# A change to a kernel

A Trainium2 kernel in raw Bass. Each change is traced through the code before it is run; then its result is given, and at the end why.

## The inputs

From the reference program:

~~~python
D_MODEL = 1024
BATCH = 1
SEQ = 2048
DEPTH = 1
DEC_BATCH = 8
DEC_SEQ = 1
PAST_LEN = 2048
PAGE_SIZE = 128
N_HEADS = 8
QK_NOPE = 128
QK_ROPE = 64
V_DIM = 128
Q_RANK = 256
KV_RANK = 128
ATT_WIDTH = N_HEADS * V_DIM
SOFTMAX_SCALE = (QK_NOPE + QK_ROPE) ** -0.5
ROPE_BASE = 10000.0
Q_BLOCK = 128
NEG_INF = -1e30
POOL_WINDOWS = (2, 4, 8, 16)
N_POOL_GROUPS = 4
POOL_GROUP_DIM = 128
POOL_WIDTH = N_POOL_GROUPS * POOL_GROUP_DIM
POOL_HIST = 15
EPS = 1e-6
OFF_KV = Q_RANK
OFF_KR = OFF_KV + KV_RANK
OFF_ZA = OFF_KR + QK_ROPE
OFF_UP = OFF_ZA + ATT_WIDTH
OFF_ZP = OFF_UP + POOL_WIDTH
OFF_GA = OFF_ZP + POOL_WIDTH
OFF_GP = OFF_GA + D_MODEL
IN_COLS = OFF_GP + D_MODEL
SPLIT_POINTS = (OFF_KV, OFF_KR, OFF_ZA, OFF_UP, OFF_ZP, OFF_GA, OFF_GP)
kernel_name = "mla_pool_gated_hybrid_step"
_drawn_inputs = setup_inputs
def setup_inputs(seed: int = 0) -> dict:
    key = jax.random.key(seed)
    ks = jax.random.split(key, 24)
    n_pages = PAST_LEN // PAGE_SIZE
    n_used = DEC_BATCH * n_pages
    n_phys = n_used + n_used // 4
    def nrm(k, shape, scale):
        return jax.random.normal(k, shape, dtype=jnp.float32) * scale
    def gain(k, shape):
        return 1.0 + 0.05 * jax.random.normal(k, shape, dtype=jnp.float32)
    page_table = jax.random.permutation(ks[0], n_phys)[:n_used].reshape(DEC_BATCH, n_pages).astype(jnp.int32)
    return {
        "x_prompt": nrm(ks[1], (BATCH, SEQ, D_MODEL), 1.0),
        "x_sample": nrm(ks[2], (DEC_BATCH, DEC_SEQ, D_MODEL), 1.0),
        "cache_ckv": nrm(ks[3], (DEPTH, n_phys, PAGE_SIZE, KV_RANK), 1.0),
        "cache_krope": nrm(ks[4], (DEPTH, n_phys, PAGE_SIZE, QK_ROPE), 1.0),
        "state_pool": nrm(ks[5], (DEPTH, DEC_BATCH, POOL_HIST, POOL_WIDTH), 1.0),
        "page_table": page_table,
        "g_pre": gain(ks[6], (DEPTH, D_MODEL)),
        "w_in": nrm(ks[7], (DEPTH, D_MODEL, IN_COLS), D_MODEL ** -0.5),
        "g_q": gain(ks[8], (DEPTH, Q_RANK)),
        "w_uq": nrm(ks[9], (DEPTH, Q_RANK, N_HEADS * (QK_NOPE + QK_ROPE)), Q_RANK ** -0.5),
        "g_kv": gain(ks[10], (DEPTH, KV_RANK)),
        "w_uk": nrm(ks[11], (DEPTH, KV_RANK, N_HEADS, QK_NOPE), KV_RANK ** -0.5),
        "w_uv": nrm(ks[12], (DEPTH, KV_RANK, N_HEADS, V_DIM), KV_RANK ** -0.5),
        "w_o_att": nrm(ks[13], (DEPTH, ATT_WIDTH, D_MODEL), ATT_WIDTH ** -0.5),
        "w_pool": nrm(ks[14], (DEPTH, N_POOL_GROUPS, POOL_GROUP_DIM, POOL_GROUP_DIM), POOL_GROUP_DIM ** -0.5),
        "pool_scale": gain(ks[15], (DEPTH, POOL_WIDTH)),
        "w_o_pool": nrm(ks[16], (DEPTH, POOL_WIDTH, D_MODEL), POOL_WIDTH ** -0.5),
        "w_out": nrm(ks[17], (DEPTH, D_MODEL, D_MODEL), D_MODEL ** -0.5),
        "g_final": gain(ks[18], (D_MODEL,)),
    }
def setup_inputs(seed=0):
    import zlib
    import numpy as np
    out = dict(_drawn_inputs(seed))
    spreads = {}
    factors = {'cache_ckv': 5.279, 'cache_krope': 8.0, 'g_q': 8.0, 'pool_scale': 4.223}
    for name, (base, spread) in spreads.items():
        noise = np.random.default_rng([zlib.crc32(name.encode()), seed]).standard_normal(out[name].shape)
        drawn = base * np.exp(spread * noise) if base else spread * noise
        out[name] = __import__('jax').numpy.asarray(drawn.astype(out[name].dtype))
    for name, factor in factors.items():
        out[name] = (out[name] * factor).astype(out[name].dtype)
    return out
~~~

## The kernel

This version passes the check below. Parts that the changes do not touch are left out, as marked.

~~~python
import math
from contextlib import ExitStack
import numpy as np
import concourse.bass as bass
from concourse import mybir
f32 = mybir.dt.float32
f32r = mybir.dt.float32r
i32 = mybir.dt.int32
ALU = mybir.AluOpType
ACT = mybir.ActivationFunctionType
AX = mybir.AxisListType
P = 128
D = 1024
# ... lines 14 to 32 left out
PT = SEQ // P
# ... lines 34 to 49 left out
NGRP = NH // HG
# ... lines 51 to 58 left out
HD = KD // 2
NAP, HA = 4, 258
TA = 2 * HA
TOKA = NAP * TA
LAST = SEQ - (NAP - 1) * TA
# ... lines 64 to 69 stand in the diff
    if not isinstance(value, int) or value > 0:
        e.wait_ge(sem, value)
def wait_all(e, known, count, *waits):
# ... lines 73 to 109 left out
    parts, at = [], 0
# ... lines 111 to 135 left out
def project(nc, io, keep, block):
    with ExitStack() as ctx:
        def sb(name, shape, dt=f32):
            return ctx.enter_context(nc.sbuf_tensor("a_" + name, shape, dt))
        def sem(name):
            return ctx.enter_context(nc.semaphore("a_" + name))
# ... lines 142 to 279 left out
        def _(pool):
# ... lines 281 to 296 left out
            for i in range(1, LAST_STEP + 1):
# ... lines 298 to 309 left out
                if i <= NT:
# ... lines 311 to 322 left out
                    pool.tensor_tensor(norm[:, K0 + H2:K0 + ROPE], kcos[:, H2:ROPE], ksin[:, 0:H2],
                                       ALU.add).then_inc(kro_ok, 1)
# ... lines 325 to 411 left out
        def _(dve):
            def tokens(n):
                slot, width = n % 2, NARROW if n == 0 else P
                source = xt_first if n == 0 else xt[:, slot, :, :]
# ... lines 416 to 577 left out
QUERY = 5 * 16
# ... lines 579 to 628 left out
def attend_orders():
    units = PT * NGRP
# ... lines 631 to 660 left out
    def needs(step):
# ... lines 662 to 681 left out
        if kind == "Q":
            out, before = [], slot_before(u)
# ... lines 684 to 737 left out
def attend(nc, io, keep, early, block):
    with ExitStack() as ctx:
        def sb(name, shape, dt=f32):
            return ctx.enter_context(nc.sbuf_tensor("b_" + name, shape, dt))
        def sem(name):
            return ctx.enter_context(nc.semaphore("b_" + name))
# ... lines 744 to 764 left out
        t_ok, pt_hi, pt_ok, v_ok, ol_ok = sem("t_ok"), sem("pt_hi"), sem("pt_ok"), sem("v_ok"), sem("ol_ok")
        o_out = keep["o_out"]
        quarters = [nc.alloc_sbuf_tensor_at(f"b_quarters{n}", [P, 4, UNIT], f32,
                                            offset=keep["rows_at"] + n * 4 * UNIT * 4) for n in range(2)]
        sums = [nc.alloc_sbuf_tensor_at(f"b_sums{n}", [P, 4, UNIT], f32,
                                        offset=keep["rows_at"] + (2 + n) * 4 * UNIT * 4) for n in range(2)]
        added, pair_io = sem("added"), [sem("pair_io0"), sem("pair_io1")]
# ... lines 772 to 777 left out
        units = PT * NGRP
# ... lines 779 to 793 left out
        def _(sp):
# ... lines 795 to 825 left out
                store(u)
            def load_quarters(n):
                if n == 0:
# ... lines 829 to 851 stand in the diff
            pool.memset(q[:, :, :, :], 0.0).then_inc(q_zero, 1)
            pool.memset(qd[:, :, :, :], 0.0).then_inc(q_zero, 1)
            def add_quarters(n):
                pool.wait_ge(q_ok, n + FIRST_SUMS + 2)
# ... lines 856 to 873 stand in the diff
            pool.wait_ge(rows_ok, 1)
            for sequence in range(EARLY_N):
                fetch_latents(pool, io, rows, sequence, early["cn"][sequence], early["cache_in"][sequence])
                if sequence < EARLY_R:
                    fetch_rotary(pool, io, rows, sequence, early["rn"][sequence], early["cache_in"][sequence])
            pool.wait_ge(t_ok, last_turn(units - 2))
# ... lines 880 to 885 left out
        def _(act):
            turned_stored(act)
            for step in orders["ACT"]:
# ... lines 889 to 892 left out
                if kind == "Q":
                    before = slot_before(u)
                    if before >= 0:
                        act.wait_ge(s_ok, number["S", before, HG - 1, chunks(before) - 1] + 1)
# ... lines 897 to 908 left out
                elif kind == "H":
                    n = number["T", u, step[2]]
                    act.wait_ge(t_ok, n + 1)
# ... lines 912 to 920 left out
        def _(dve):
            turned_stored(dve)
            def decode_queries():
                dve.wait_ge(pages_in, 32)
                dve.scalar_tensor_tensor(rows[:, :], pages[:, :], PAGE // RUN, run[:, :], ALU.mult,
                                         ALU.add).then_inc(rows_ok, 1)
# ... lines 927 to 930 left out
            for step in orders["DVE"]:
# ... lines 932 to 934 left out
                if kind == "C":
# ... lines 936 to 941 left out
                    if u >= SMALL and c == 0:
                        dve.wait_ge(t_ok, last_turn(u - 2))
# ... lines 944 to 963 left out
                elif kind == "I":
# ... lines 965 to 968 left out
                    if parts(u) == 2:
                        whole = both[:, spare:spare + 1]
                        dve.tensor_tensor(whole, total[:, at, 0:1], total[:, at, 1:2], ALU.add).then_inc(sum_ok, 1)
# ... lines 972 to 984 left out
        def _(pe):
            assert orders["PE"][0:NS] == [("S", 0, h, 0) for h in range(NS)]
            for step in orders["PE"][NS:]:
# ... lines 988 to 997 left out
                elif step[0] == "T":
# ... lines 999 to 1006 left out
                    mm.then_inc(t_ok, 1)
# ... lines 1008 to 1051 left out
SLOTS = slot_order()
SLOT = {step: s for s, step in enumerate(SLOTS)}
# ... lines 1054 to 1058 left out
A_BANK, B_BANK, C_BANK = (4, 0), (1, 2), 3
# ... lines 1060 to 1067 left out
def merge_ahead(nc, ctx, keep, early):
    def sem(name):
        return ctx.enter_context(nc.semaphore("d_" + name))
    ahead = {name: sem(name) for name in ("h_hi", "h_ok", "t_ok", "w_hi", "w_ok", "olat_out", "unit_ok")}
# ... lines 1072 to 1076 left out
    def at(first, name, shape, dt=f32):
        return nc.alloc_sbuf_tensor_at("d_" + name, shape, dt, offset=first)
# ... lines 1079 to 1087 left out
    for n, (t_at, two_at, one_at) in enumerate(((at_t[0], upper, rotary), (at_t[1], after_t, high))):
# ... lines 1089 to 1109 left out
def unit_high(act, ahead, s):
    act.wait_ge(ahead["w_in"][s % WS], (QUERY if s % WS < 4 else 0) + 16 * (s // WS + 1))
# ... lines 1112 to 1116 left out
def load_h(sp, io, ahead, q):
# ... lines 1118 to 1120 left out
    for half in range(2):
        sp.dma_start(ahead["hf"][q % 2][:, half, :], io["ht"][:, HD * half + i, c * TA:c * TA + TA]
                     ).then_inc(ahead["h_in"][q % 2], 16)
def h_sums(pool, ahead, q):
    hf, tt, t_ok = ahead["hf"][q % 2], ahead["tt"], ahead["t_ok"]
    pool.wait_ge(ahead["h_in"][q % 2], QUERY + 32 * (q // 2 + 1))
# ... lines 1127 to 1129 left out
    pool.tensor_tensor(tt[:, 0, :], hf[:, 0, right], hf[:, 0, left], ALU.subtract).then_inc(t_ok, 1)
    pool.tensor_tensor(tt[:, 2, :], hf[:, 1, right], hf[:, 0, right], ALU.subtract).then_inc(t_ok, 1)
    pool.wait_ge(t_ok, 4 * q + 1)
    pool.tensor_tensor(tt[:, 1, :], hf[:, 1, right], tt[:, 0, :], ALU.subtract).then_inc(t_ok, 1)
    pool.wait_ge(t_ok, 4 * q + 3)
    pool.tensor_tensor(tt[:, 3, :], hf[:, 1, left], tt[:, 1, :], ALU.subtract).then_inc(t_ok, 1)
def h_parts(ahead, q, part):
    one, two, sums = ahead["operands"][q // HD % 2]
# ... lines 1138 to 1142 left out
def h_high(act, ahead, q, members=(0, 1, 2)):
    high, exact = h_parts(ahead, q, 0), h_exact(ahead, q)
    for n in members:
        if n == 0:
            act.wait_ge(ahead["h_in"][q % 2], QUERY + 32 * (q // 2 + 1))
        if n == 2:
            act.wait_ge(ahead["t_ok"], 4 * q + 4)
# ... lines 1150 to 1155 left out
def product(pe, ahead, s):
    g, p = SLOTS[s]
    one, two, sums = ahead["operands"][g // PAIRS % 2]
# ... lines 1159 to 1163 left out
def early_decode(nc, ctx):
    def sb(name, shape, dt=f32):
        return ctx.enter_context(nc.sbuf_tensor("e_" + name, shape, dt))
# ... lines 1167 to 1178 left out
    at = bass.IndirectOffsetOnAxis(ap=rows[:, sequence:sequence + 1], axis=0)
    pool.indirect_dma_start(cn[:, :, :].rearrange("p t r -> p (t r)"), None, io["cache_ckv"], at).then_inc(cache_in, 16)
def fetch_rotary(pool, io, rows, sequence, rn, cache_in):
    at = bass.IndirectOffsetOnAxis(ap=rows[:, sequence:sequence + 1], axis=0)
    pool.indirect_dma_start(rn[:, :, :].rearrange("p t r -> p (t r)"), None, io["cache_krope"],
                            at).then_inc(cache_in, 16)
def decode(nc, io, keep, early, ahead):
    with ExitStack() as ctx:
        def sb(name, shape, dt=f32):
            return ctx.enter_context(nc.sbuf_tensor("c_" + name, shape, dt))
        def sem(name):
            return ctx.enter_context(nc.semaphore("c_" + name))
# ... lines 1191 to 1227 left out
        w_ok, h_ok, unit_ok = ahead["w_ok"], ahead["h_ok"], ahead["unit_ok"]
# ... lines 1229 to 1351 left out
        def _(pe):
# ... lines 1353 to 1430 left out
            product(pe, ahead, 0).then_inc(unit_ok, 1)
# ... lines 1432 to 1436 left out
RAW_ORDER = (18, 19, 20, 21, 22, 23, 24, 25, 26, 27)
GROUPS_C, TAIL_C = 8, 2056 - 2048
TWO, HALF = 2 * P, D // 2
# ... lines 1440 to 1447 left out
MOVED = (("w_quarters", 0), ("w_quarters", 2), ("w_moved", 1), ("w_moved", 0), ("w_moved", 2), ("w_moved", 3),
# ... lines 1449 to 1451 left out
NMOVED = HD * len(MOVED)
# ... lines 1453 to 1456 left out
def value_slot(c, step):
    if c == 0:
        return SLOT[UV_FIRST + step, 5]
    return unit_slot(c - 1, UV_AT + step)
def merge(nc, io, keep, ahead):
    with ExitStack() as ctx:
        def at(first, name, shape, dt=f32):
            return nc.alloc_sbuf_tensor_at("d_" + name, shape, dt, offset=first)
        def sem(name):
            return ctx.enter_context(nc.semaphore("d_" + name))
# ... lines 1467 to 1501 left out
        t_at, two_at, one_at = where["t"], where["two"], where["one"]
        gat = at(t_at[0], "gat", [P, 2, NH, T], f32r)
# ... lines 1504 to 1513 left out
        saf_at = [t_at[0] + 8 * NH * T + n * token_row for n in range(4)]
        saf_at += [zsp_at + 8 * NG * T] + [where["hf"] + (4 + n) * token_row for n in range(3)]
        saf = [at(first, f"saf{n}", [P, T]) for n, first in enumerate(saf_at)]
        piece, chunk_at = 4 * HALF, 8 * HALF
        wide_at = [t_at[1] + n * chunk_at for n in range(3 * HD)] + [where["scores"] + n * chunk_at for n in range(HD)]
        ws_at, free_at = where["low_end"], one_at[1]
        over_at = where["pool"] + 2 * 4 * 7 * P
# ... lines 1521 to 1528 stand in the diff
        assert len(RAW_ORDER) * piece <= 8 * NH * T
        gfin = at(where["gap"], "gfin", [P, D])
        after = two_at[0] - 1312
# ... lines 1532 to 1536 left out
        kept = [[[at(kept_at[2 * i + a], f"kept0_{i}_{a}", [P, 7, P], f32r) for a in range(2)] for i in range(HD)],
                [[at(t_at[0] + (2 * i + a) * 3584, f"kept1_{i}_{a}", [P, 7, P], f32r) for a in range(2)]
                 for i in range(HD)]]
        y = [[at(y0_at + n * 4 * D, f"y0_{n}", [P, D]) for n in range(2)],
             [at(y1_at, "y1_0", [P, D]), at(t_at[0] + 8 * 3584, "y1_1", [P, D])]]
        assert y0_at + 8 * D <= const + 576 and t_at[0] + 8 * 3584 + 4 * D <= t_at[1]
        u2c, p1c = at(u2c_at, "u2c", [P, HALF]), at(p1c_at, "p1c", [P, HALF])
# ... lines 1544 to 1551 left out
        w_in, w_hi, w_ok, unit_ok = ahead["w_in"], ahead["w_hi"], ahead["w_ok"], ahead["unit_ok"]
        h_in, h_ok = ahead["h_in"], ahead["h_ok"]
        evicted, added, sig_ok, mul_ok = sem("evicted"), sem("added"), sem("sig_ok"), sem("mul_ok")
# ... lines 1555 to 1561 left out
        ol_in, zs_in = keep["q_in"][0:2], keep["o_out"]
        OL_BASE, ZS_BASE = QUERY * (PT * NGRP // 2 - 3), 16 * PT * NGRP // 2
        ol_hi, ol_ok, uv_ok, gated_ok, gated_hi, gated_lo = (
# ... lines 1565 to 1571 stand in the diff
        moved_in = [gp_out, sem("moved_in1")]
        raw_in = moved_in[0]
        MOVED_BASE = (GP_BASE + 16 * NG * NAP, 0)
        RAW_BASE = MOVED_BASE[0] + 16 * 9
        NG_ALL = NAP * PAIRS
        kind_of = lambda g: TILE_PAIRS[g % PAIRS][0][0]
# ... lines 1578 to 1585 left out
        pool_at = lambda g: g // PAIRS * NG + g % PAIRS
        pool_groups = [g for g in range(NG_ALL) if g % PAIRS < NG]
# ... lines 1588 to 1592 left out
        def first_sum(g):
            if kind_of(g) == "U":
                return u[:, g % PAIRS, HIST:HIST + TA]
# ... lines 1596 to 1607 stand in the diff
                                                                   and step[0] < GROUPS_C)}
        add_join, total = {}, ADD_BASE
        for step in JOIN:
# ... lines 1611 to 1619 left out
        H_STEP = {PAIRS * (c - 1) + 3 + 2 * i: HD * c + i for c in range(1, NAP) for i in range(HD)}
        LOAD_H = {SLOT[g - 1, 5]: q for g, q in H_STEP.items()}
        STORE_SECOND = {SLOT[g, 4] + 5: g for g in range(NG_ALL) if kind_of(g) != "U"}
        STORE_FIRST = {SLOT[g, 3] + 6: g for g in range(NG_ALL) if kind_of(g) != "U"}
        STORE_POOL = {SLOT[g + POOL_MM + 1, 1]: g for g in pool_groups}
# ... lines 1625 to 1628 left out
        VALUE = {value_slot(c, step): (c, step) for c in range(NC) for step in range(NH + 2)}
        LOAD_GP = {SLOT[58, 1]: 0} | {unit_slot(c, 2): c for c in range(1, NC)}
        SPLIT_GP = {SLOT[60, 5]: 0} | {unit_slot(c, 5): c for c in range(1, NC)}
# ... lines 1632 to 1640 stand in the diff
        LOAD_STAGED = {unit_slot(NC - 1, at): i for i, at in enumerate((5, 6, 12, 13))}
# ... lines 1642 to 1648 stand in the diff
        LOAD_WUV, SPLIT_WUV = SLOT[46, 5], SLOT[49, 1]
        staged_row = lambda n: staged[n % (2 if n < HD else 3)]
        pair_of = lambda g, p: g + 2 if p == 3 else g + 1
# ... lines 1652 to 1654 left out
        def _(sp):
            def load_sa(c, n):
                if c or n >= 4:
                    sp.wait_ge(sa_in[n % 4], SA_BASE[n % 4] + 16 * (2 * c + n // 4))
# ... lines 1659 to 1661 left out
            def load_sp(c, n):
                before = 4 * c + n // 2
                wait(sp, sp_in[n % 2], 16 * before)
# ... lines 1665 to 1670 left out
            def load_moved(m):
                source, part = MOVED[m // HD]
                wait(sp, moved_ok, MOVED_OK + m - 1 if m >= 2 else 0)
                sp.dma_start(moved_f[m % 2][:, :], io[source][m % HD, part, :, :]).then_inc(moved_in[m % 2], 16)
            def load_raw(m):
                source, part = MOVED[m // HD]
                sp.dma_start(raw[m][:, :], io[source][m % HD, part, :, :]).then_inc(raw_in, 16)
# ... lines 1678 to 1699 left out
            def first_stored():
                for n in range(4):
                    sp.wait_ge(out_out[n], OUT_BASE[n] + 16 * (OUTS // NAP // 4))
            sp.dma_start(wpl_f[:, :, :], io["w_pool"]).then_inc(const_in, 16)
            sp.dma_start(io["hist_out"], io["hist"][:, 1:HIST, :]).then_inc(y_out, 16)
            for s in range(UNITS):
# ... lines 1706 to 1710 left out
                if s in STORE_SECOND:
                    g = STORE_SECOND[s]
                    c, (kind, n) = g // PAIRS, TILE_PAIRS[g % PAIRS][1]
# ... lines 1714 to 1717 left out
                    to = io["zs" if kind == "ZA" else "sp"]
                    sp.dma_start(to[:, n, c * TA:c * TA + TA], out_slot(g, 2)[:, :]
                                 ).then_inc(out_out[out_number[g, 2] % 4], 16)
                if s in STORE_FIRST:
                    g = STORE_FIRST[s]
                    c, (kind, n) = g // PAIRS, TILE_PAIRS[g % PAIRS][0]
# ... lines 1724 to 1727 left out
                    to = io["zs" if kind == "ZA" else "sa"]
                    sp.dma_start(to[:, n, c * TA:c * TA + TA], out_slot(g, 1)[:, :]
                                 ).then_inc(out_out[out_number[g, 1] % 4], 16)
                if s in STORE_POOL:
                    g = STORE_POOL[s]
                    c, n = g // PAIRS, g % PAIRS
                    sp.wait_ge(gated_p, pool_at(g) + 1)
                    sp.dma_start(io["gp"][:, n, c * TA:c * TA + TA], gpo[:, :]).then_inc(gp_out, 16)
                if s == SLOT[PAIRS * (NAP - 1) + 6, 5]:
                    sp.wait_ge(added, add_count[PAIRS * (NAP - 1) + NG - 1, 3])
                    sp.dma_start(io["u_tail"], u[:, :, LAST:LAST + TAIL]).then_inc(y_out, 16)
                if s == LOAD_WUV:
                    sp.wait_ge(h_ok, 3 * HD * NAP)
# ... lines 1741 to 1744 left out
                if s in LOAD_OL:
# ... lines 1746 to 1748 left out
                    if n == NH + 2:
                        sp.wait_ge(unit_ok, FIRST)
# ... lines 1751 to 1760 left out
                if s in LOAD_GP:
                    c = LOAD_GP[s]
                    if c == 0:
                        sp.wait_ge(y_out, 32)
                        sp.wait_ge(gp_out, GP_BASE + 16 * NG * NAP)
                    wait(sp, gp_lo, c)
                    sp.dma_start(gpf[:, :, :], io["gp"][:, :, c * T:c * T + T]).then_inc(gp_in, 16)
                if s == SLOT[61, 5]:
# ... lines 1769 to 1774 left out
                    load_sa(*LOAD_SA[s])
                if s in LOAD_SP:
                    load_sp(*LOAD_SP[s])
# ... lines 1778 to 1797 stand in the diff
                if s in LOAD_STAGED:
                    load_staged(0, LOAD_STAGED[s])
                if s in LOAD_RAW:
                    if LOAD_RAW[s][0] == 0:
                        sp.wait_ge(unit_ok, tile_slot(NC - 1, KD, 0))
                        sp.wait_ge(moved_ok, MOVED_OK + 18)
                    for n in LOAD_RAW[s]:
                        load_raw(RAW_ORDER[n])
# ... lines 1806 to 1808 left out
            sp.wait_ge(unit_ok, UNITS)
# ... lines 1810 to 1814 left out
            for n, (g, p) in enumerate(JOIN):
                sp.wait_ge(unit_ok, UNITS + n)
# ... lines 1817 to 1828 left out
                if (g, p) == (0, 7):
                    sp.wait_ge(moved_ok, MOVED_OK + NMOVED)
# ... lines 1831 to 1843 left out
        def _(act):
# ... lines 1845 to 1847 left out
            def second_result(g):
                to = sig if kind_of(g) != "GA" else out_slot(g, 2)
# ... lines 1850 to 1854 left out
                act.activation(to[:, 0:HA], bank[A_BANK[g % 2]][:, 0:HA], ACT.Sigmoid)
                act.activation(to[:, HA:TA], c22[g % 2][:, :], ACT.Sigmoid).then_inc(sig_ok, 1)
            def first_result(g):
                to = sig if kind_of(g) != "GA" else out_slot(g, 1)
# ... lines 1859 to 1863 left out
                act.activation(to[:, :], cm[g % 2][:, :], ACT.Sigmoid).then_inc(sig_ok, 1)
            def value_step(c, step):
                if step < NH:
                    h = step
                    act.wait_ge(ol_in[h % 2], OL_BASE + 16 * (c * (NH // 2) + h // 2 + 1))
                    wait(act, uv_ok, c * NH + h - 1)
# ... lines 1870 to 1877 stand in the diff
                act.wait_ge(moved_in[m % 2], MOVED_BASE[m % 2] + 16 * (m // 2 + 1))
                act.activation(moved[m][:, 0, :], moved_f[m % 2][:, :], ACT.Copy).then_inc(moved_hi, 1)
            def high_raw(m):
                act.wait_ge(raw_in, RAW_BASE + 16 * len(RAW_ORDER))
                act.activation(moved[m][:, 0, :], raw[m][:, :], ACT.Copy).then_inc(moved_hi, 1)
            def high_staged(q, i):
# ... lines 1884 to 1891 stand in the diff
                act.wait_ge(added, add_join[q, 3])
                if q >= 2:
                    act.wait_ge(rinv_ok, 3 * (q - 1))
                for t in range(2):
                    for part in range(2):
                        n = 4 * q + 2 * t + part
                        wait(act, ss_ok, n - 2)
                        act.activation(bank[JUNK_BANK[n % 3]][:, :], y[q % 2][t][:, part * HALF:part * HALF + HALF], ACT.Square,
                                       accum_out=stat[:, q % 2, part, t:t + 1]).then_inc(ss_ok, 1)
            for s, (g, p) in enumerate(SLOTS):
                act.wait_ge(unit_ok, s + 1)
# ... lines 1903 to 1941 left out
            for c in range(NC):
                for j, (kind, n) in enumerate(TILES_LAST):
                    for a in range(2):
                        s = tile_slot(c, j, a)
                        act.wait_ge(unit_ok, s + 1)
# ... lines 1947 to 1957 left out
            for n, (g, p) in enumerate(JOIN):
                act.wait_ge(unit_ok, UNITS + n + 1)
# ... lines 1960 to 1972 left out
                for i in JOIN_STAGED.get((g, p), ()):
# ... lines 1974 to 1981 left out
            for part in range(2):
                n = 4 * GROUPS_C + part
                act.wait_ge(ss_ok, n - 2)
                act.activation(bank[JUNK_BANK[n % 3]][0:TAIL_C, :], y_tail[0:TAIL_C, part * HALF:part * HALF + HALF], ACT.Square,
                               accum_out=stat[0:TAIL_C, 0, part, 0:1]).then_inc(ss_ok, 1)
        @block.gpsimd
        def _(pool):
# ... lines 1989 to 1994 left out
            def windows(g):
                n, c = g % PAIRS, g // PAIRS
# ... lines 1997 to 2000 left out
                source, start = u[:, n, :], 0
                for level in range(levels[n]):
                    shift = 1 << level
                    start += shift
                    to = win[level % 2]
                    made = pool.tensor_tensor(to[:, start:HIST + TA], source[:, start:HIST + TA],
                                              source[:, start - shift:HIST + TA - shift], ALU.add)
                    source = to
                    if level < levels[n] - 1 or c in (0, NAP - 1):
# ... lines 2010 to 2012 left out
                if c == 0:
                    if n == 0:
                        pool.wait_ge(const_in, 64)
                    pool.tensor_tensor(source[:, HIST:2 * HIST], source[:, HIST:2 * HIST], head[:, n, :],
                                       ALU.mult).then_inc(sum_ok, 1)
                if c == NAP - 1:
                    if n == 0:
                        pool.wait_ge(const_lo, 2)
                    new = slice(HIST + LAST, HIST + LAST + NDEC)
                    pool.tensor_tensor(source[:, new], hsum[:, n, :], u[:, n, new], ALU.add).then_inc(sum_ok, 1)
# ... lines 2023 to 2039 stand in the diff
                pool.wait_ge(staged_in[n % 2], STAGED_BASE + 48 * (n // 2 + 1))
                pool.tensor_tensor(st[:, 4, :], st[:, 0, :], st[:, 3, :], ALU.add).then_inc(t_ok, 1)
                pool.tensor_tensor(st[:, 6, :], st[:, 1, :], st[:, 0, :], ALU.subtract).then_inc(t_ok, 1)
                pool.wait_ge(t_ok, before + 1)
                pool.tensor_tensor(st[:, 5, :], st[:, 4, :], st[:, 1, :], ALU.subtract).then_inc(t_ok, 1)
                pool.wait_ge(t_ok, before + 3)
                pool.tensor_tensor(st[:, 7, :], st[:, 2, :], st[:, 5, :], ALU.subtract).then_inc(t_ok, 1)
            def rms(rows, r, tiles, squared, before):
                pool.wait_ge(ss_ok, squared)
                pool.tensor_tensor(stat[0:rows, r, 2, 0:tiles], stat[0:rows, r, 0, 0:tiles], stat[0:rows, r, 1, 0:tiles],
                                   ALU.add).then_inc(rinv_ok, 1)
                pool.wait_ge(rinv_ok, before + 1)
                pool.tensor_scalar(stat[0:rows, r, 2, 0:tiles], stat[0:rows, r, 2, 0:tiles], 1.0 / D, EPS, ALU.mult,
                                   ALU.add).then_inc(rinv_ok, 1)
                pool.wait_ge(rinv_ok, before + 2)
                pool.tensor_tensor(stat[0:rows, r, 3, 0:tiles], stat[0:rows, r, 2, 0:tiles],
                                   half_c[0:rows, 0:1].to_broadcast([rows, tiles]), ALU.pow).then_inc(rinv_ok, 1)
# ... lines 2057 to 2064 stand in the diff
                    values_low(0, g - UV_FIRST)
            for c in range(NC):
                if c == NC - 1:
# ... lines 2068 to 2082 left out
        def _(dve):
            dve.memset(u[:, :, 0:HIST], 0.0).then_inc(const_lo, 1)
            def small_low():
                dve.wait_ge(const_in, 64)
                for n, w in enumerate(WINDOWS):
                    sums = dve.tensor_reduce(
                        hsum[:, n, :],
                        hist[:, n, :].rearrange("p (n h) -> p n h", n=NDEC)[:, :, HIST - (w - 1):HIST], AX.X, ALU.add)
                dve.wait_ge(const_hi, 1)
                split(dve, wpl[:, 1, :, :], wpl_f[:, :, :], wpl[:, 0, :, :]).then_inc(const_lo, 1)
            def second_product(g):
                dve.wait_ge(sig_ok, sig_count[g, 2])
                if kind_of(g) == "U":
                    to = zsp[:, g % PAIRS, :]
                else:
                    to = out_slot(g, 2)
                    wait_out(dve, g, 2)
                dve.tensor_tensor(to[:, 0:HA], bank[A_BANK[g % 2]][:, 0:HA], sig[:, 0:HA], ALU.mult)
                dve.tensor_tensor(to[:, HA:TA], c22[g % 2][:, :], sig[:, HA:TA], ALU.mult).then_inc(mul_ok, 1)
# ... lines 2102 to 2119 left out
            def low_moved(m):
                dve.wait_ge(moved_hi, MOVED_HI + m + 1)
                split(dve, moved[m][:, 1, :], moved_f[m % 2][:, :], moved[m][:, 0, :]).then_inc(moved_ok, 1)
            def low_raw(m):
                dve.wait_ge(moved_hi, MOVED_HI + 18 + RAW_ORDER.index(m) + 1)
                split(dve, moved[m][:, 1, :], raw[m][:, :], moved[m][:, 0, :]).then_inc(moved_ok, 1)
# ... lines 2126 to 2130 left out
            def quarter(g, t, part):
                return y[g % 2][t][:, part * HALF:part * HALF + HALF]
# ... lines 2133 to 2139 left out
            for s, (g, p) in enumerate(SLOTS):
                dve.wait_ge(unit_ok, s + 1)
                if p == 2:
                    dve.wait_ge(evicted, evict_count[g, 1])
                    if g % PAIRS == 0:
                        wait(dve, carried, g // PAIRS)
# ... lines 2146 to 2149 left out
                    dve.tensor_tensor(first_sum(g)[:, 0:HA], bank[C_BANK][:, 0:HA], p1[:, :], ALU.add).then_inc(added, 1)
                if p == 3:
                    dve.tensor_tensor(first_sum(g)[:, HA:TA], bank[B_BANK[g % 2]][:, 0:HA], u2[g % 2][:, :],
                                      ALU.add).then_inc(added, 1)
                unit_low(dve, ahead, s + LEAD)
                if p == 7:
                    dve.wait_ge(evicted, evict_count[g, 7])
                    dve.tensor_tensor(c22[g % 2][:, :], bank[B_BANK[g % 2]][:, 0:HA], u3[:, :], ALU.add).then_inc(added, 1)
# ... lines 2158 to 2167 left out
                if p == 1 and g - POOLED in pool_groups:
# ... lines 2169 to 2171 left out
                    dve.scalar_tensor_tensor(pooled[:, :], win[(levels[pg] - 1) % 2][:, HIST:HIST + TA],
                                             1.0 / WINDOWS[pg], u[:, pg, HIST:HIST + TA], ALU.mult,
                                             ALU.subtract).then_inc(pl_f, 1)
# ... lines 2175 to 2194 left out
            for c in range(NC):
                for j, (kind, n) in enumerate(TILES_LAST):
                    for a in range(2):
                        s = tile_slot(c, j, a)
                        dve.wait_ge(unit_ok, s + 1)
                        if kind == "OA" and a == 1:
                            dve.wait_ge(sa_in[n % 4], SA_BASE[n % 4] + 16 * (2 * c + n // 4 + 1))
# ... lines 2202 to 2210 left out
                        if kind == "OP":
                            dve.wait_ge(yp_ok, c * KD + out_n + 1)
                            dve.wait_ge(ya_ok, c * KD + out_n + 1)
                            dve.tensor_tensor(saf[out_n][:, :], saf[out_n][:, :], gate[:, :], ALU.add).then_inc(m_ok, 1)
# ... lines 2215 to 2223 left out
            for n, (g, p) in enumerate(JOIN):
                if (g, p) == (GROUPS_C, 2):
                    scale(GROUPS_C - 1)
                dve.wait_ge(unit_ok, UNITS + n + 1)
                a_bank, b_bank = bank[A_BANK[g % 2]][:, :], bank[B_BANK[g % 2]][:, :]
                if g == GROUPS_C:
# ... lines 2230 to 2232 left out
                    dve.tensor_tensor(y_tail[0:TAIL_C, part], y_tail[0:TAIL_C, part],
                                      bank[C_BANK if p == 1 else A_BANK[0]][0:TAIL_C, :], ALU.add).then_inc(added, 1)
                elif p == 2:
                    dve.wait_ge(evicted, evict_join[g, 1])
                    dve.tensor_tensor(p1c[:, :], p1c[:, :], bank[C_BANK][:, :], ALU.add).then_inc(added, 1)
                elif p == 5:
                    dve.wait_ge(x_in, 32 * g + 32)
                    dve.wait_ge(added, add_join[g, 2])
                    dve.tensor_tensor(quarter(g, 0, 0), quarter(g, 0, 0), p1c[:, :], ALU.add).then_inc(added, 1)
                elif p == 7:
                    dve.wait_ge(evicted, evict_join[g, 7])
                    dve.tensor_tensor(p1c[:, :], p1c[:, :], b_bank, ALU.add).then_inc(added, 1)
                    dve.wait_ge(added, add_join[g, 7] - 1)
                    dve.tensor_tensor(quarter(g, 1, 1), quarter(g, 1, 1), p1c[:, :], ALU.add).then_inc(added, 1)
                elif p == 4:
                    dve.tensor_tensor(quarter(g, 1, 0), quarter(g, 1, 0), a_bank, ALU.add).then_inc(added, 1)
                elif p == 3:
                    dve.tensor_tensor(u2c[:, :], u2c[:, :], b_bank, ALU.add).then_inc(added, 1)
                    dve.wait_ge(added, add_join[g, 3] - 1)
                    dve.tensor_tensor(quarter(g, 0, 1), quarter(g, 0, 1), u2c[:, :], ALU.add).then_inc(added, 1)
# ... lines 2253 to 2265 left out
        def _(pe):
# ... lines 2267 to 2274 left out
            for s, (g, p) in enumerate(SLOTS):
                if s:
                    pe.wait_ge(w_ok, s + 1)
                    if p == 1:
                        if g % PAIRS == 0:
                            pe.wait_ge(h_ok, 3 * HD * (g // PAIRS + 1))
# ... lines 2281 to 2294 left out
                    product(pe, ahead, s).then_inc(unit_ok, 1)
# ... lines 2296 to 2307 left out
            for c in range(NC):
                for j, (kind, n) in enumerate(TILES_LAST):
                    for a in range(2):
# ... lines 2311 to 2313 left out
                        if kind == "OP":
# ... lines 2315 to 2320 left out
                            three_products(pe, bank[OP_BANK[a]][:, 0:T], lambda part, k: w[:, part, k, :],
                                           lambda part, k: gpl[:, part, k, :], NG).then_inc(unit_ok, 1)
                        else:
# ... lines 2324 to 2327 left out
                            three_products(pe, bank[LAST_BANK[n % 2]][:, 0:T], lambda part, k: w[:, part, k, :],
                                           lambda part, k: gat[:, part, HD * a + k, :], HD, first=a == 0, last=a == 1
                                           ).then_inc(unit_ok, 1)
                        if s in VALUE and 1 <= VALUE[s][1] <= NH:
                            value_product(c + 1, VALUE[s][1] - 1)
            def tail_product(out, pairs):
# ... lines 2334 to 2337 left out
                mm.then_inc(unit_ok, 1)
            pe.wait_ge(yp_ok, NC * KD - 1)
            pe.wait_ge(ya_ok, NC * KD)
            for g, p in JOIN:
# ... lines 2342 to 2352 left out
                if g == 0:
                    pe.wait_ge(moved_ok, MOVED_OK + HD * MOVED_OF[p] + HD)
# ... lines 2355 to 2368 left out
                to = bank[C_BANK if p == 2 else (B_BANK if p in (5, 3) else A_BANK)[g % 2]][:, :]
                of = kept[g % 2]
                three_products(pe, to, lambda a, k: of[k][a][:, KEPT_OF[p], :],
                               lambda b, k: moved[HD * MOVED_OF[p] + k][:, b, :], HD, first=p in (1, 2, 5),
                               again=p in (6, 7, 4, 3)).then_inc(unit_ok, 1)
# ... lines 2374 to 2380 left out
def build(nc, io):
    with ExitStack() as ctx:
        def sb(name, shape, dt=f32):
            return ctx.enter_context(nc.sbuf_tensor(name, shape, dt))
        keep = {
            "from": -(-nc.sbuf_base // 32) * 32 + 4 * P,
            "ident": sb("ident", [P, P]),
            "dead": nc.sbuf_base,
            "mask": sb("mask", [P, 512]),
            "kt": sb("kt", [P, NT, 4, P], f32r),
# ... lines 2391 to 2410 left out
        keep["sums_out"] = [ctx.enter_context(nc.semaphore(f"k_sums_out{n}")) for n in range(2)]
        keep["s_ok"] = ctx.enter_context(nc.semaphore("k_s_ok"))
        keep["ps"] = [ctx.enter_context(nc.psum_tensor(f"b_ps{n}", [P, 512], f32)) for n in range(8)]
        at = keep["rows_at"] = nc.sbuf_base
# ... lines 2415 to 2451 left out
def laid_out(x_prompt, x_sample, cache_ckv, cache_krope, state_pool, page_table, g_pre, w_in, g_q, w_uq,
# ... lines 2453 to 2472 left out
    w_pairs = np.empty((PAIRS, 4, P, HD, P), np.float32)
# ... lines 2474 to 2477 left out
    w_quarters = np.empty((HD, 4, P, HALF), np.float32)
# ... lines 2479 to 2531 left out
    io = {name: nc.dram_tensor("in_" + name, arrays[name].shape, mybir.dt.from_np(arrays[name].dtype),
                               kind="ExternalInput").ap() for name in INPUTS}
# ... lines 2534 to 2541 left out
~~~

## The check

Each version is built for the chip and then run in the instruction-level simulator with its race detector on. The run must end, and the outputs must be finite and agree with the reference within bounds. A version can fail by a data race, a semaphore race, a deadlock, NaN or inf, wrong values, a read of memory that it has not written, or a refusal by the build. The simulator fills memory that was never written with NaN and refuses most reads of bytes that still belong to an earlier tile.

## Change 1, to the kernel above

~~~diff
--- before.py
+++ after.py
@@ -64,6 +64,7 @@
 PAIRS = 2 * NG + KD
 UNIT = HD * P
 FIRST_SUMS = SMALL + 2
+NSUMS = PAIRS + 4
 def split(e, low, source, high):
     return e.tensor_tensor(low, source, high.bitcast(f32), ALU.subtract)
 def wait(e, sem, value):
@@ -829,23 +830,27 @@
                     sp.wait_ge(q_ok, SMALL)
                     sp.wait_ge(s_ok, number["S", SMALL - 1, HG - 1, chunks(SMALL - 1) - 1] + 1)
                 wait(sp, added, 4 * n - 4)
-                sp.dma_start(quarters[n % 2][:, :, :], io["w_pairs"][n, :, :, :].rearrange("q p c -> p q c")
+                source = io["w_pairs"][n, :, :, :] if n < PAIRS else io["w_quarters"][n - PAIRS, :, :, :]
+                sp.dma_start(quarters[n % 2][:, :, :], source.rearrange("q p c -> p q c")
                              ).then_inc(pair_io[n % 2], 16)
             def store_sums(n):
                 sp.wait_ge(added, 4 * n + 4)
-                sp.dma_start(io["w_sums"][n, :, :, :].rearrange("q p c -> p q c"), sums[n % 2][:, :, :]
+                to = io["w_sums"][n, :, :, :] if n < PAIRS else io["w_moved"][n - PAIRS, :, :, :]
+                sp.dma_start(to.rearrange("q p c -> p q c"), sums[n % 2][:, :, :]
                              ).then_inc(keep["sums_out"][n % 2], 16)
             for u in range(SMALL + 2, units):
                 load(u)
                 store(u - 6)
-                if FIRST_SUMS + 2 <= u < FIRST_SUMS + 2 + PAIRS:
+                if FIRST_SUMS + 2 <= u < FIRST_SUMS + 2 + NSUMS:
                     load_quarters(u - FIRST_SUMS - 2)
-                if FIRST_SUMS + 4 <= u < FIRST_SUMS + 4 + PAIRS:
+                if FIRST_SUMS + 4 <= u < FIRST_SUMS + 4 + NSUMS:
                     store_sums(u - FIRST_SUMS - 4)
+            for n in range(units - FIRST_SUMS - 4, NSUMS):
+                store_sums(n)
             for u in range(units - 6, units):
                 store(u)
             for n in range(2):
-                sp.wait_ge(keep["sums_out"][n], 8 * PAIRS)
+                sp.wait_ge(keep["sums_out"][n], 8 * NSUMS)
         @block.gpsimd
         def _(pool):
             turned_stored(pool)
@@ -856,18 +861,26 @@
                 pool.wait_ge(pair_io[n % 2], 16 * (n // 2) + 16)
                 wait(pool, keep["sums_out"][n % 2], 16 * (n // 2))
                 of, to = quarters[n % 2], sums[n % 2]
-                pool.tensor_tensor(to[:, 0, :], of[:, 2, :], of[:, 3, :], ALU.add).then_inc(added, 1)
-                pool.tensor_tensor(to[:, 2, :], of[:, 0, :], of[:, 2, :], ALU.subtract).then_inc(added, 1)
-                pool.wait_ge(added, 4 * n + 1)
-                pool.tensor_tensor(to[:, 1, :], to[:, 0, :], of[:, 0, :], ALU.subtract).then_inc(added, 1)
-                pool.wait_ge(added, 4 * n + 3)
-                pool.tensor_tensor(to[:, 3, :], of[:, 1, :], to[:, 1, :], ALU.subtract).then_inc(added, 1)
+                if n < PAIRS:
+                    pool.tensor_tensor(to[:, 0, :], of[:, 2, :], of[:, 3, :], ALU.add).then_inc(added, 1)
+                    pool.tensor_tensor(to[:, 2, :], of[:, 0, :], of[:, 2, :], ALU.subtract).then_inc(added, 1)
+                    pool.wait_ge(added, 4 * n + 1)
+                    pool.tensor_tensor(to[:, 1, :], to[:, 0, :], of[:, 0, :], ALU.subtract).then_inc(added, 1)
+                    pool.wait_ge(added, 4 * n + 3)
+                    pool.tensor_tensor(to[:, 3, :], of[:, 1, :], to[:, 1, :], ALU.subtract).then_inc(added, 1)
+                else:
+                    pool.tensor_tensor(to[:, 0, :], of[:, 1, :], of[:, 0, :], ALU.subtract).then_inc(added, 1)
+                    pool.tensor_tensor(to[:, 2, :], of[:, 3, :], of[:, 1, :], ALU.subtract).then_inc(added, 1)
+                    pool.wait_ge(added, 4 * n + 1)
+                    pool.tensor_tensor(to[:, 1, :], of[:, 3, :], to[:, 0, :], ALU.subtract).then_inc(added, 1)
+                    pool.wait_ge(added, 4 * n + 3)
+                    pool.tensor_tensor(to[:, 3, :], of[:, 2, :], to[:, 1, :], ALU.subtract).then_inc(added, 1)
             for u in range(READY, units):
                 query_low(pool, keep, u)
-                if FIRST_SUMS < u <= FIRST_SUMS + PAIRS:
+                if FIRST_SUMS < u <= FIRST_SUMS + NSUMS:
                     add_quarters(u - FIRST_SUMS - 1)
             for n in range(2):
-                pool.wait_ge(keep["sums_out"][n], 8 * PAIRS)
+                pool.wait_ge(keep["sums_out"][n], 8 * NSUMS)
             for sem_ in stored:
                 pool.wait_ge(sem_, 16 * NT)
             pool.wait_ge(q_ok, units)
@@ -1521,8 +1534,6 @@
         wide_at += [free_at, free_at + chunk_at, where["scores"] - 2 * chunk_at, where["scores"] - chunk_at]
         wide_at += [ws_at + n * chunk_at for n in range(5)] + [over_at + n * chunk_at for n in range(3)]
         moved = [at(first, f"moved{n}", [P, 2, HALF], f32r) for n, first in enumerate(wide_at)]
-        quarters = at(t_at[0], "quarters", [P, 4, HALF])
-        changed = at(t_at[0] + 16 * HALF, "changed", [P, 4, HALF])
         moved_f = [at(where["gap"] + n * piece, f"moved_f{n}", [P, HALF]) for n in range(2)]
         raw_at = {m: t_at[0] + n * piece for n, m in enumerate(RAW_ORDER)}
         raw = {m: at(first, f"raw{m}", [P, HALF]) for m, first in raw_at.items()}
@@ -1565,7 +1576,7 @@
             sem("ol_hi"), sem("ol_ok"), sem("uv_ok"), sem("gated_ok"), sem("gated_hi"), sem("gated_lo"))
         gp_in, gp_hi, gp_lo = keep["kr_out"], sem("gp_hi"), sem("gp_lo")
         sa_in = [*keep["sums_out"], sem("sa_in2"), sem("sa_in3")]
-        SA_BASE = (8 * PAIRS, 8 * PAIRS, 0, 0)
+        SA_BASE = (8 * NSUMS, 8 * NSUMS, 0, 0)
         sp_in = [sem("sp_in0"), sem("sp_in1")]
         ya_ok, yp_ok, m_ok = sem("ya_ok"), sem("yp_ok"), sem("m_ok")
         x_in, y_out, ss_ok, rinv_ok, y_ok = sem("x_in"), sem("y_out"), sem("ss_ok"), sem("rinv_ok"), sem("y_ok")
@@ -1596,12 +1607,10 @@
             return cm[g % 2][:, :]
         m_out = out_out
         M_BASE = tuple(base + 16 * OUTS // 4 for base in OUT_BASE)
-        quarters_in, changed_out = h_in
-        H_BASE = QUERY + 16 * HD * NAP
         t_ok, added_t = ahead["t_ok"], 4 * HD * NAP
         moved_hi, moved_ok, MOVED_HI, MOVED_OK = const_hi, const_lo, 2, 3
         staged_in, STAGED_BASE = ol_in, OL_BASE + 16 * NC * NH // 2
-        TURN_BASE = added_t + 4 * HD
+        TURN_BASE = added_t
         kept_hi, kept_ok, KEPT_BASE = ahead["h_hi"], h_ok, 3 * HD * NAP
         EV_BASE, ADD_BASE = len(evict_count), len(add_count)
         evict_join = {step: EV_BASE + n + 1 for n, step in enumerate(step for step in JOIN if step[1] in (1, 6, 7)
@@ -1632,9 +1641,6 @@
         LOAD_SA = {unit_slot(c, n + (1 if c else 3)): (c, n) for c in range(NC) for n in range(KD) if c or n >= 4}
         LOAD_SP = {unit_slot(c, 10 + n if n < 4 else 16 + n): (c, n) for c in range(NC) for n in range(KD)}
         STORE_M = {unit_slot(c, 21 + n): (c, n) for c in range(NC) for n in range(KD)}
-        last_pass = PAIRS * (NAP - 1)
-        LOAD_QUARTERS = {SLOT[last_pass + 1, 2] if k == 0 else SLOT[last_pass + 1 + k, 6]: k for k in range(HD)}
-        STORE_CHANGED = {SLOT[last_pass + 2 + k, 6]: k for k in range(HD)}
         SPLIT_MOVED = {unit_slot(m // 4, (3 if m // 4 else 5) + 3 * (m % 4)): m for m in range(16)}
         SPLIT_MOVED |= {unit_slot(NC - 1, 7): 16, unit_slot(NC - 1, 9): 17}
         LOAD_MOVED = {s: m for s, m in SPLIT_MOVED.items()}
@@ -1642,7 +1648,7 @@
         SPLIT_STAGED = {unit_slot(NC - 1, at): i for i, at in enumerate((9, 10, 14, 16))}
         LOAD_RAW = {unit_slot(NC - 1, 19 + k): (2 * k, 2 * k + 1) for k in range(5)}
         JOIN_RAW = {(0, 1): RAW_ORDER[0:5], (0, 2): RAW_ORDER[5:8], (0, 6): RAW_ORDER[8:10]}
-        JOIN_STAGED = {(0, 6): (0,), (0, 5): (1,), (0, 7): (2, 3)}
+        JOIN_STAGED = {(0, 1): (0,), (0, 2): (1,), (0, 6): (2,), (0, 7): (3,)}
         for g in range(1, GROUPS_C - 1):
             JOIN_STAGED |= {(g - 1, 3): (0, 1), (g, 2): (2,), (g, 6): (3,)}
         CARRY = {SLOT[PAIRS * c + 10, 5]: c for c in range(NAP - 1)}
@@ -1778,20 +1784,8 @@
                 if s in STORE_M:
                     c, n = STORE_M[s]
                     store_m(c, n)
-                if s in LOAD_QUARTERS:
-                    k = LOAD_QUARTERS[s]
-                    sp.wait_ge(unit_ok, SLOT[last_pass - 1, 3] + 1)
-                    wait(sp, t_ok, added_t + 4 * k if k else 0)
-                    sp.dma_start(quarters[:, :, :], io["w_quarters"][k, :, :, :].rearrange("q p c -> p q c")
-                                 ).then_inc(quarters_in, 16)
-                if s in STORE_CHANGED:
-                    k = STORE_CHANGED[s]
-                    sp.wait_ge(t_ok, added_t + 4 * k + 4)
-                    sp.dma_start(io["w_moved"][k, :, :, :].rearrange("q p c -> p q c"), changed[:, :, :]
-                                 ).then_inc(changed_out, 16)
                 if s in LOAD_MOVED:
                     if LOAD_MOVED[s] == 0:
-                        sp.wait_ge(changed_out, H_BASE + 16 * HD)
                         sp.wait_ge(sig_ok, len(sig_count))
                         sp.wait_ge(unit_ok, FIRST)
                     load_moved(LOAD_MOVED[s])
@@ -1870,8 +1864,6 @@
                     act.activation(ols[h % 2][:, 0, :], latents(olf, c, h)[:, :], ACT.Copy).then_inc(ol_hi, 1)
                 if 2 <= step < NH + 2:
                     h = step - 2
-                    if c == 0 and h == 0:
-                        act.wait_ge(changed_out, H_BASE + 16 * HD)
                     act.wait_ge(gated_ok, c * NH + h + 1)
                     act.activation(gat[:, 0, h, :], gated[:, :], ACT.Copy).then_inc(gated_hi, 1)
             def high_moved(m):
@@ -1884,8 +1876,8 @@
                 n = HD * q + i
                 if n == 1:
                     act.wait_ge(gp_lo, NC)
-                if n == HD:
-                    act.wait_ge(moved_ok, MOVED_OK + NMOVED)
+                if HD <= n < HD + 3:
+                    act.wait_ge(moved_ok, MOVED_OK + NMOVED - len(RAW_ORDER) + (5, 8, 10)[n - HD])
                 act.wait_ge(t_ok, TURN_BASE + 4 * n + 4)
                 act.activation(kept[q % 2][i][0][:, :, :], staged_row(n)[:, 1:8, :], ACT.Copy).then_inc(kept_hi, 1)
             def squares(q):
@@ -2023,17 +2015,6 @@
             def values_low(c, h):
                 pool.wait_ge(ol_hi, c * NH + h + 1)
                 split(pool, ols[h % 2][:, 1, :], latents(olf, c, h)[:, :], ols[h % 2][:, 0, :]).then_inc(ol_ok, 1)
-            def change(k):
-                pool.wait_ge(quarters_in, H_BASE + 16 * k + 16)
-                if k:
-                    pool.wait_ge(changed_out, H_BASE + 16 * k)
-                of, to, before = quarters, changed, added_t + 4 * k
-                pool.tensor_tensor(to[:, 0, :], of[:, 1, :], of[:, 0, :], ALU.subtract).then_inc(t_ok, 1)
-                pool.tensor_tensor(to[:, 2, :], of[:, 3, :], of[:, 1, :], ALU.subtract).then_inc(t_ok, 1)
-                pool.wait_ge(t_ok, before + 1)
-                pool.tensor_tensor(to[:, 1, :], of[:, 3, :], to[:, 0, :], ALU.subtract).then_inc(t_ok, 1)
-                pool.wait_ge(t_ok, before + 3)
-                pool.tensor_tensor(to[:, 3, :], of[:, 2, :], to[:, 1, :], ALU.subtract).then_inc(t_ok, 1)
             def staged_sums(q, i):
                 n = HD * q + i
                 st, before = staged_row(n), TURN_BASE + 4 * n
@@ -2057,8 +2038,6 @@
             for g in range(NG_ALL):
                 if g in H_STEP:
                     h_sums(pool, ahead, H_STEP[g])
-                if 0 <= g - 2 - PAIRS * (NAP - 1) < HD:
-                    change(g - 2 - PAIRS * (NAP - 1))
                 if g >= 2 and g - 2 in pool_groups:
                     windows(g - 2)
                 if UV_FIRST <= g < UV_FIRST + NH:
~~~

### Trace

1. The hunks in order.
 - `NSUMS = PAIRS + 4`. PAIRS = 2*NG + KD = 8 + 8 = 16, so NSUMS = 20.
 - Attend, SP: `load_quarters` and `store_sums` run for n = 0..19. For n >= 16 the source is `w_quarters` and the target `w_moved`. A trailing store loop is added, and the final wait becomes 8*20.
 - Attend, Pool: a second formula for n >= 16, longer loop bound, final wait 160.
 - Merge: SBUF names `quarters` and `changed` go; SA_BASE becomes 160; `quarters_in`, `changed_out` and H_BASE go; TURN_BASE falls by 16.
 - Merge tables: LOAD_QUARTERS and STORE_CHANGED go; JOIN_STAGED for row 1 is spread over (0,1), (0,2), (0,6), (0,7).
 - Merge, SP/ACT/Pool: the quarter load and store, two `changed_out` waits and `change(k)` go; `high_staged` waits in three grades.

2. Shapes of the new transfers. `quarters[n % 2]` is [P, 4, UNIT], with UNIT = HD*P = 512. `w_quarters` is (HD, 4, P, HALF), with HALF = D//2 = 512. Index n - PAIRS runs 0..3 and HD = 4. After `rearrange("q p c -> p q c")` both sides are [128, 4, 512]. The removed code used the same pattern on `w_moved[k]`.

3. Are the new sums the old ones? Old `change`: to0 = of1 - of0, to2 = of3 - of1, to1 = of3 - to0, to3 = of2 - to1. The new else branch has the same four. The read of to0 follows `added >= 4n+1`; the read of to1 follows 4n+3. Pool increments give 4n+1 for to0, 4n+2 for to2 and 4n+3 for to1, as for n < 16. Those waits meet the Trainium skill's warning that consecutive Pool instructions are no barrier between its cores.

4. Slots by hand. n = 0: load waits nothing on `added`, Pool waits `pair_io[0] >= 16`. n = 2: load waits `added >= 4`, which means sum 0 is finished and buffer 0 is free; Pool waits `sums_out[0] >= 16`. n = 16: load waits 60, Pool waits `pair_io[0] >= 144` and `sums_out[0] >= 128`, which is eight stores (0, 2, .., 14). n = 19: load waits 72, Pool waits `pair_io[1] >= 160` and `sums_out[1] >= 144`, nine stores 1..17. Each semaphore ends at ten stores, 160 = 8*20.

5. Does the SP loop have room for all twenty? Loads need FIRST_SUMS + 22 <= units. The definitions of SMALL and HG are left out. The trailing `range(units - FIRST_SUMS - 4, NSUMS)` begins exactly at the first store the u loop did not reach. With units 32 and SMALL 8 (a trial value), loads fill u = 12..31, and stores 18 and 19 fall to the tail. With more units the tail is empty. No printed line contradicts the room.

6. Can the tail lock? Pool at u = 30 in the trial adds n = 19 and needs the load SP issues at u = 31. Earlier trips have the same distance: Pool at u needs SP at u + 1. Sum 19 also needs store 17, issued in the u loop at u = 31, not in the tail. Stores 18 and 19 need only `added` 76 and 80. SP's order gives no circle among these lines; what `load(31)` and `store(25)` wait for is left out.

7. Who orders the `w_moved` writes before `load_moved`? SP itself waits `sums_out >= 160` on both semaphores at the end of its attend stream, and the later loads are on SP. The Trainium skill says a DMA's data has landed once the full increment has arrived. So the removed `changed_out` wait is covered. Its neighbours, `sig_ok` and `unit_ok >= FIRST`, remain.

8. SA_BASE: `sa_in` begins with the two `sums_out` semaphores. Their end value is 160, and 8*NSUMS is 160. The `load_sa` and DVE waits add 16 steps to that base. The old 128 would have let them pass early; the hunk moved it.

9. t_ok: `h_sums` runs q = 0..15, four increments each, reaching 64 = 4*HD*NAP. The old `change` brought it to 80. TURN_BASE = 64 now, so `staged_sums` n = 0 waits 65 and 67 and `high_staged` waits 68. These agree.

10. Removed ACT wait before `gat`. `gat` sits at `t_at[0]`, which held pass-2 operands, then `quarters` and `changed`. The latter have gone. Are the pass-2 PE reads finished? ACT does `unit_ok >= s + 1` before each value step, and the first `gat` write is at SLOT[UV_FIRST + 2, 5]. The UV_FIRST line is left out, but the removed wait needed the store at SLOT[53, 6], and LOAD_WUV and SPLIT_WUV stand at groups 46 and 49, so the write lies in the last pass (groups 48 up). PE completes matmuls in program order, so pass 2 has been read.

11. `h_in` users: `load_h`, `h_sums`, `h_high` use QUERY + 32*(q//2+1), ending at QUERY + 16*HD*NAP. Nothing printed after that uses it.

12. Now the early `kept[1]` writes over `raw`. `kept1_i_a` is at t_at[0] + (2i+a)*3584; `raw` piece k is at t_at[0] + 2048*k.
 - i = 0: bytes 0..7167, raw 0..3. Wait MOVED_OK + 28 - 10 + 5 covers the 18 earlier splits and raw 0..4, to byte 10239.
 - i = 1: 7168..14335, raw 3..6. Wait for eight covers up to 16383.
 - i = 2: 14336..21503, raw 7..9. Wait for ten covers all 20480; the rest was `gat`, whose PE reads ended before UNITS.
 - i = 3: 21504..28671, beyond raw, still at (0,7) as before.
 `moved_ok` is raised by DVE after it reads raw, and DVE's `low_raw` waits for the `moved_hi` of `high_raw`, ACT's own earlier read, so the same wait covers that read too. NMOVED is 28, as RAW_ORDER ends at 27. The low half follows `kept_hi`.

13. Does ACT block itself at (0,1)? It waits for DVE to split raw 0..4, whose highs are JOIN_RAW[(0,1)] on ACT. The old (0,6) step waited for all 28 while its own JOIN_RAW held the last two, so raw highs come before staged highs within a step, or the old version would have hung. DVE at (0,1) and (0,2) needs `evicted` of (0,1), whose ACT line is in the left-out part before the staged loop.

14. Does row n = 4 arrive in time for ACT at (0,1)? It needs `staged_in`, from SP. Its issue lines are left out. Slot 1 was last used by n = 3, in the last pass; n = 5 uses slot 2, n = 6 slot 0, n = 7 slot 1 again after n = 4. If the load follows JOIN_STAGED it moves with the table; nothing printed places it later.

15. Weighing. The counts, shapes and bases were all moved together, and each removed wait has a replacement in the printed lines. The riskiest new access is the ACT write of `kept1_0` over raw 0..3 at (0,1); `if HD <= n < HD + 3` with threshold 18 + 5 closes it. The residual risk is a hang through the left-out join loads or attend's last trips. The forecast is a pass.

Verdict before the run: it passes the check (chance of passing: 77 in 100).

### Result

The version passed the check.

## Why change 1 passed

A near version deadlocked:

~~~text
DeadlockException: Deadlock detected!
simulate(): machine quiescent with 29 timeline(s) still parked — deadlock:
  core 0 I-12095: parked on SemWait { wait: SyncWait { sync_type: semaphore, id: 168, ant_name: Some("e_cache_in0"), wait_mode: sem_ge_imm, wait_value: Some(32), wait_reg: None }, receive_overhead_ns: 29 }
  core 0 I-12114: parked on SemWait { wait: SyncWait { sync_type: semaphore, id: 97, ant_name: Some("barrier_Pool_Activation_PE_DVE_SP_release"), wait_mode: sem_ge_imm, wait_value: Some(1), wait_reg: None }, receive_overhead_ns: 4 }
[cut]
~~~

From that version to this one:

~~~diff
--- before.py
+++ after.py
@@ -846,4 +846,6 @@
                 if FIRST_SUMS + 4 <= u < FIRST_SUMS + 4 + NSUMS:
                     store_sums(u - FIRST_SUMS - 4)
+            for n in range(units - FIRST_SUMS - 4, NSUMS):
+                store_sums(n)
             for u in range(units - 6, units):
                 store(u)
~~~

The likeliest break was the end of attend: both SP and Pool now wait for `8*NSUMS`, 160, on each `sums_out`, which is ten stores apiece. The u loop stores n = u - FIRST_SUMS - 4, so its last trip reaches only units - FIRST_SUMS - 5. The added `for n in range(units - FIRST_SUMS - 4, NSUMS)` issues exactly the rest, before SP's 160 wait.

The near version differs by those two lines alone. The pass implies that all twenty loads fit the u loop, so units is at least FIRST_SUMS + 22; the deadlock implies that the tail is not empty, so it starts at 18 or 19. Without it one or both semaphores stop at 144, and SP and Pool wait for ever.

The printed part of the message parks a wait on `e_cache_in0` at 32, which the Pool fetches `fetch_latents` and `fetch_rotary` for sequence 0 raise. Pool issues them after its own `sums_out` wait, so Pool likely sat at 160. The message as cut does not name a `sums_out` wait.

The deciding rule comes from the code: a wait is met only if enough increments are issued, and those that its own engine issues must stand before it. With the tail, stores 18 and 19 need only `added` 76 and 80, which Pool reaches before its own 160 wait.

On a chip. No chip run of this version is shown, and a pass in the simulator leaves that open.

The trace in hindsight. The forecast was right. No step that carries the verdict is false. Two side remarks are loose: step 5's "With more units the tail is empty" holds only from two units more, since 33 in its trial would still leave store 19 to the tail, and step 13's `evicted` wait of DVE is printed for (0, 2) but not for (0, 1). Step 5 decided it: it worked out that the trailing range starts at the first store the u loop misses, and step 4 gives the ten stores per semaphore that the 160 waits demand. Step 6 closed the circle question for the tail. The trial of 32 units and SMALL 8 was a guess; the near run settles that the tail holds at least one store. Step 10 rested on the left-out UV_FIRST, step 12 on an inferred NMOVED of 28, and steps 13 and 14 on left-out join lines for the ACT order and the arrival of row n = 4; the pass settles these doubts for the simulator only.

To carry over. When a change adds trips to transfers issued a fixed lag behind inside another loop, and raises the final waits to match, count which trips the loop really reaches and check that a drain before the wait issues exactly the rest.
